# Mixed HGRN recurrence and near/far attention block with output projection

A Trainium2 kernel in raw Bass, and a series of changes to it. Each change is traced through the code, then its result is given.

The prologue normalizes and transposes 16 tiles of `x` and splits them into `u_hi` and `u_lo`. Four HGRN units then run over `HG_STEPS` and four attention units over `attention_steps`, while each unit but the last computes the next unit's values and gates in its `T` steps. PE does the matmuls and transposes into eight banks, ACT and DVE evacuate and transform them, Pool gates tiles and forms weight remainders, and SP issues the loads and stores. The arena `room` is divided by `Room` objects whose tiles overlie one another in different phases. Counting semaphores order every cross-engine access, and a last phase projects `mixed` with the output weights, adds the residual and normalizes.

## The inputs

The reference program's inputs, by name, type and shape:

~~~text
x: float32 [1, 2048, 1024]
norm_w: float32 [1, 1024]
w_in: float32 [1, 1024, 4096]
hgrn_lb_logits: float32 [2, 512]
hg_norm_w: float32 [1, 512]
w_out: float32 [1, 1024, 1024]
final_norm_w: float32 [1024]
~~~

## The kernel

This version passes the check below. Parts that the changes do not touch are left out, as marked.

~~~python
from contextlib import ExitStack
import numpy as np
import concourse.bass as bass
from concourse import mybir
F32 = mybir.dt.float32
F32R = mybir.dt.float32r
I32 = mybir.dt.int32
ALU = mybir.AluOpType
ACT = mybir.ActivationFunctionType
P = 128
SEQ, D = 2048, 1024
KT_N = D // P
TILES = SEQ // P
HG_UNITS, AT_UNITS = 4, 4
UNITS = HG_UNITS + AT_UNITS
GC = 256
PIECES = 4
OUT_GROUPS = D // GC
X_SLOTS = 4
MX_SLOTS = 4
BLOCKS = 4
BT = SEQ // BLOCKS
CH = BT // P
HD = 64
EPS = 1e-6
PARTS = 3
LEVELS = 5
FILLS = 14
MASKED = -1e30
ONE = 1
HG_STEPS = ([("P", 0), ("K", 0), ("L", 0), ("P", 1)] + [("T", t) for t in range(5)]
            + [("M", 0), ("K", 1), ("L", 1), ("P", 2), ("O", 0), ("T", 5), ("T", 6)]
            + [("M", 1), ("Z", 0), ("K", 2), ("L", 2), ("P", 3), ("O", 1), ("T", 7), ("T", 8)]
            + [("M", 2), ("Z", 1), ("K", 3), ("L", 3), ("T", 9), ("O", 2)] + [("T", t) for t in range(10, 15)]
            + [("M", 3), ("Z", 2), ("T", 15), ("O", 3), ("Z", 3)])
SPLIT_AT = {"prologue": (1, 4, 7, 10), "hgrn": (8, 10, 11, 13), "attention": (1, 4, 7, 10)}
def tiles_before(kind, b):
    return sum(k == "T" for k, _ in HG_STEPS[:HG_STEPS.index((kind, b))])
def odd_before(kind, b):
    return tiles_before(kind, b) // 2 * 2
def blocks_before(kind, tile):
    return sum(k == kind for k, _ in HG_STEPS[:HG_STEPS.index(("T", tile))])
def attention_steps(with_next):
    steps = [("X", 0, 0), ("X", 1, 0), ("Y", 0, 0), ("X", 2, 0), ("Y", 1, 0), ("X", 3, 0), ("Y", 2, 0), ("X", 4, 0),
             ("Y", 3, 0)]
    steps = [(k, i, part) for k, i, _ in steps for part in (range(PARTS) if k == "X" else (0,))]
    nxt = 0
    for i in range(TILES + 2):
        if i + 5 < TILES:
            filler = [("X", i + 5, part) for part in range(PARTS)]
        elif with_next:
            filler = [("T", nxt, part) for part in range(PARTS)]
            nxt += 1
        else:
            filler = []
        if i < TILES:
            steps.append(("G", i, 0))
        steps += filler[0:1]
        closes = i >= 2 and (i - 2) % CH == CH - 1
        if closes:
            steps.append(("E", (i - 2) // CH, 0))
            steps.append(("C", (i - 2) // CH, 0))
            steps += filler[1:2]
        if 1 <= i <= TILES:
            steps.append(("F", i - 1, 0))
        if i < TILES:
            steps.append(("N", i, 0))
        if 1 <= i <= TILES:
            steps.append(("B", i - 1, 0))
        if not closes:
            steps += filler[1:2]
        if i + 4 < TILES:
            steps.append(("Y", i + 4, 0))
        if 1 <= i <= TILES:
            steps.append(("H", i - 1, 0))
        if i < TILES:
            steps.append(("R", i, 0))
        steps += filler[2:3]
        if 1 <= i <= TILES:
            steps.append(("W", i - 1, 0))
            if (i - 1) % CH == CH - 1:
                steps.append(("D", (i - 1) // CH, 0))
    if with_next:
        steps += [("T", t, part) for t in range(nxt, TILES) for part in range(PARTS)]
    return steps
def build(nc, x, w_groups, norm_w, gate_g, lb_logits, final_w, rope, near_mask, far_mask, tri_masks, out):
    vg_dram = nc.dram_tensor("values_gates", (UNITS, SEQ, GC), F32, kind="Internal").ap()
    mixed_dram = nc.dram_tensor("mixed", (SEQ, D), F32, kind="Internal").ap()
    stat_dram = nc.dram_tensor("far_stats", (AT_UNITS, BLOCKS, BT * 4), F32, kind="Internal").ap()
    with ExitStack() as ctx:
        def sb(name, shape, dt=F32):
            return ctx.enter_context(nc.sbuf_tensor(name, shape, dt))
        def sem(name):
            return ctx.enter_context(nc.semaphore(name))
        bank = [ctx.enter_context(nc.psum_tensor(f"bank{i}", [P, 512], F32)) for i in range(8)]
        u_hi = sb("u_hi", [P, KT_N, SEQ], F32R)
        u_lo = sb("u_lo", [P, KT_N, SEQ], F32R)
        w_hi = [sb(f"w_hi{s}", [P, KT_N, GC], F32R) for s in range(2)]
        w_lo = [sb(f"w_lo{s}", [P, KT_N, GC], F32R) for s in range(2)]
        stage = [sb(f"stage{s}", [P, 2, GC]) for s in range(2)]
        ident = sb("ident", [P, P])
        vg_tile = [sb(f"vg_tile{s}", [P, GC]) for s in range(2)]
        sg_tile = [sb(f"sg_tile{s}", [P, P]) for s in range(2)]
        nw = sb("nw", [P, KT_N])
        ROOM = 14160
        room = sb("room", [P, ROOM])
        class Room:
            def __init__(self):
                self.at = 0
            def take(self, *shape):
                n = int(np.prod(shape))
                a = room[:, self.at:self.at + n]
                self.at += n
                assert self.at <= ROOM, self.at
                if len(shape) == 2:
                    a = a.rearrange("p (a b) -> p a b", a=shape[0])
                elif len(shape) == 3:
                    a = a.rearrange("p (a b c) -> p a b c", a=shape[0], b=shape[1])
                return a
# ... lines 120 to 137 left out
        p = Room()
        p.at = r.at - 2 * CH * GC - 2 * CH
        xt = [p.take(D) for _ in range(2)]
        p2 = Room()
        p2.at = (3 * P + 2 * HG_UNITS + 2 + 3 * HG_UNITS + 16 + (HG_UNITS + 1) * P + P)
        xn = [p2.take(D) for _ in range(2)]
        xsq = p2.take(D)
        un = [p2.take(KT_N, P) for _ in range(2)]
        xt += [p2.take(D) for _ in range(2)]
        ss, rstd = p2.take(TILES), p2.take(TILES)
        assert p2.at <= r.at - 2 * CH * GC - 2 * CH
        c = Room()
        c.at = r.at
        rope_at = r.at
        rope_sb = c.take(TILES, 2, HD // 2)
        a = Room()
        roped = [a.take(4, HD) for _ in range(2)]
        rtmp = a.take(4, HD)
        o_at = a.at
        kT, far_v = a.take(SEQ), a.take(TILES, P)
        near_v = a.take(8, P)
        qT = [a.take(BT) for _ in range(2)]
        p_near, p_far = a.take(2, 2 * P), a.take(2, BT)
        pT = [a.take(4, P) for _ in range(3)]
        oT_near, oT_far = a.take(BT), a.take(BT)
        gate, comb = a.take(CH, P), a.take(CH, P)
        near_m, far_m = a.take(2 * P), a.take(BT)
        st_near = [a.take(CH, 4) for _ in range(2)]
        st_far = [a.take(CH, 4) for _ in range(2)]
        st_farn = [a.take(CH, 4) for _ in range(2)]
        top, ea, eb, den, rden, wa, wb, tsum = (a.take(CH, 2) for _ in range(8))
        assert a.at <= rope_at
        o = Room()
        o.at = o_at
        mx1, mx2 = o.take(D), o.take(D)
        xr = [o.take(D) for _ in range(3)]
        mx3 = o.take(D)
        xr.append(o.take(D))
        hh = [o.take(D) for _ in range(2)]
        hsq = o.take(D)
        fw = o.take(D)
        mx = [room[:, rope_at:rope_at + D], mx1, mx2, mx3]
        ms_f, rs_f, o_half = o.take(TILES), o.take(TILES), o.take(1)
        def strip(half, k):
            return [half[:, k, s * D:(s + 1) * D] for s in range(2)]
        mT_hi = [z.rearrange("p (k t) -> p k t", k=KT_N) for z in strip(u_hi, 4)]
        mT_lo = [z.rearrange("p (k t) -> p k t", k=KT_N) for z in strip(u_lo, 4)]
        wo_hi = w_hi + [u_hi[:, g, :].rearrange("p (k c) -> p k c", k=KT_N) for g in range(2)]
        wo_lo = w_lo + [u_lo[:, g, :].rearrange("p (k c) -> p k c", k=KT_N) for g in range(2)]
        const_ready, tri_landed, lb_landed = sem("const_ready"), sem("tri_landed"), sem("lb_landed")
        lb_step, lb_ready, g_landed = sem("lb_step"), sem("lb_ready"), sem("g_landed")
        x_landed0, x_landed1, xsq_done = sem("x_landed0"), sem("x_landed1"), sem("xsq_done")
        rstd_done, xn_done, xT_done = sem("rstd_done"), sem("xn_done"), sem("xT_done")
# ... lines 191 to 227 left out
        fin_stored = [fin_stored0, fin_stored1]
        def dst_of(group_slot, part):
            return (wo_hi if part == 0 else wo_lo)[group_slot]
        def out_pieces(i, with_next):
            if with_next or not TILES - 7 <= i < TILES - 1:
                return []
            return [(2 * UNITS + 1 + z // PIECES, z % PIECES) for z in range(2 * (i - TILES + 7), 2 * (i - TILES + 8))]
        INTER = 8
        def qk_bank(i):
            return bank[7] if i in (1, 3) else bank[0]
        def vz_bank(t, beside):
            return {"prologue": (bank[7], bank[0]), "hgrn": (bank[7], bank[4]),
                    "attention": (bank[0] if t < INTER else bank[1], bank[0])}[beside][t % 2]
# ... lines 241 to 243 left out
        def _(sp):
            def after(semaphore, value):
                sp.wait_ge(semaphore, value)
                if not isinstance(value, int):
                    sp.sem_inc(passed_sp, 1)
            def load_piece(n, i):
                if not (isinstance(n, int) and 4 * n + i < 2):
                    after(lo_done, n * 4 + (i - 1))
                sp.dma_start(stage[i % 2][:, :, :],
                             w_groups[bass.ds(n, 1), :, 2 * i:2 * i + 2, :].rearrange("a p k c -> (a p) k c"))\
                    .then_inc(w_landed[i % 2], 16)
            def phase1_store(U, t):
                after(gated, U * 16 + (t + 1))
                sp.dma_start(vg_dram[bass.ds(U, 1), t * P:(t + 1) * P, :].rearrange("a t c -> (a t) c"),
                             vg_tile[t % 2][:, :]).then_inc(vg_stored[t % 2], 16)
            for counted in (q_read, f_read, kt_read, st_ready, out_done0, out_done1, lev_ready, kt_mm,
                            u_mm, osq_done, rs_done, fk_ready, o_mm, out_stored0, out_stored1, s_ready,
                            pv_mm, pt_mm, yT_mm, stat_stored, comb_done, comb_stored):
                sp.sem_inc(counted, ONE)
            sp.dma_start(nw[:, :], norm_w).then_inc(const_ready, 16)
            def load_x(t):
                sp.dma_start(xt[t % X_SLOTS], x[t * P:(t + 1) * P, :]).then_inc(x_landed[t % X_SLOTS], 16)
            load_x(0)
            load_piece(0, 0)
            load_x(1)
            load_piece(0, 1)
            sp.dma_start(lb_in, lb_logits).then_inc(lb_landed, 16)
            sp.dma_start(g_all, gate_g).then_inc(g_landed, 16)
            load_x(2)
            load_piece(0, 2)
            load_x(3)
            load_piece(0, 3)
            sp.dma_start(tri, tri_masks).then_inc(tri_landed, 16)
            sp.dma_start(rope_sb, rope).then_inc(rope_landed, 16)
            for step in range(TILES + 5):
                if step >= 5:
                    phase1_store(0, step - 5)
                if step - 3 in SPLIT_AT["prologue"]:
                    load_piece(1, SPLIT_AT["prologue"].index(step - 3))
                if step + X_SLOTS < TILES:
                    after(xn_done, step + 1)
                    load_x(step + X_SLOTS)
            with sp.Fori(0, HG_UNITS) as u:
                def load_vg(b):
                    if b == 0:
# ... lines 289 to 294 left out
                for kind, i in HG_STEPS:
# ... lines 296 to 303 left out
                    elif kind == "Z":
                        after((out_done0, out_done1)[i % 2], u * 2 + (i // 2 + 1 + ONE))
                        dst = mixed_dram[i * BT:(i + 1) * BT, bass.ds(u * P, P)]
                        sp.dma_start(dst.rearrange("(c t) n -> t c n", c=CH), vg_blk[i % 2][:, :, P:GC])\
                            .then_inc(out_stored[i % 2], 16)
                        if i < 2:
                            load_vg(i + 2)
                    elif kind == "T":
                        if i in SPLIT_AT["hgrn"]:
                            load_piece(2 * u + 3, SPLIT_AT["hgrn"].index(i))
                        phase1_store(u + 1, i)
            after(out_stored[0], HG_UNITS * 32 + ONE)
            after(out_stored[1], HG_UNITS * 32 + ONE)
            sp.dma_start(near_m, near_mask).then_inc(tab_landed, 16)
            sp.dma_start(far_m, far_mask).then_inc(tab_landed, 16)
            def load_mixed(t):
                sp.dma_start(mx[t % MX_SLOTS], mixed_dram[t * P:(t + 1) * P, :]).then_inc(mx_landed[t % MX_SLOTS], 16)
            def load_residual(t):
                sp.dma_start(xr[t % MX_SLOTS], x[t * P:(t + 1) * P, :]).then_inc(xr_landed[t % MX_SLOTS], 16)
            def attention(v, with_next):
                U = v + HG_UNITS
                T0 = v * TILES
                def load_near(g):
                    if g >= 2:
                        after(pv_mm, T0 + (4 * (g - 1) + 1 + ONE))
                    src = vg_dram[bass.ds(U, 1), g * BT:(g + 1) * BT, 0:P]
                    sp.dma_start(near_v[:, (4 * g) % 8:(4 * g) % 8 + 4, :],
                                 src.rearrange("a (c t) n -> (a t) c n", c=CH)).then_inc(nv_landed[g % 2], 16)
                def load_gate(g):
                    after(comb_stored, v * 64 + (16 * g + ONE))
                    src = vg_dram[bass.ds(U, 1), g * BT:(g + 1) * BT, P:GC]
                    sp.dma_start(gate, src.rearrange("a (c t) n -> (a t) c n", c=CH)).then_inc(gate_landed, 16)
                after(vg_stored[0], U * 128 + 128)
                after(vg_stored[1], U * 128 + 128)
# ... lines 338 to 345 left out
                for kind, i, part in attention_steps(with_next):
# ... lines 347 to 368 left out
                    elif kind == "C":
                        after(comb_done, v * 4 + (i + 1 + ONE))
                        dst = mixed_dram[i * BT:(i + 1) * BT, bass.ds(U * P, P)]
                        sp.dma_start(dst.rearrange("(c t) n -> t c n", c=CH), gate).then_inc(comb_stored, 16)
                        if i + 1 < BLOCKS:
                            load_gate(i + 1)
                        elif not with_next:
                            for t in range(MX_SLOTS):
                                load_residual(t)
                            after(comb_stored, T0 * 4 + 64 + ONE)
                            sp.dma_start(fw, final_w).then_inc(tab_landed, 16)
                    elif kind == "F":
                        for n, q in out_pieces(i, with_next):
# ... lines 382 to 389 left out
            for t in range(MX_SLOTS, TILES):
# ... lines 391 to 396 left out
                if t >= MX_SLOTS:
                    z = t - MX_SLOTS
                    after(fin_done, z + 1)
                    sp.dma_start(out[z * P:(z + 1) * P, :], hh[z % 2]).then_inc(fin_stored[z % 2], 16)
            for t in range(TILES - MX_SLOTS, TILES):
                after(fin_done, t + 1)
                sp.dma_start(out[t * P:(t + 1) * P, :], hh[t % 2]).then_inc(fin_stored[t % 2], 16)
            after(fin_stored[0], TILES // 2 * 16)
            after(fin_stored[1], TILES // 2 * 16)
        @block.tensor
        def _(pe):
            def split_matmuls(dst, lhs_hi, lhs_lo, rhs_hi, rhs_lo, tiles=range(KT_N)):
                for k in tiles:
                    nc.tensor.matmul(dst, lhs_hi(k), rhs_hi(k), start=(k == 0), stop=False)
                    nc.tensor.matmul(dst, lhs_hi(k), rhs_lo(k), start=False, stop=False)
                    last = nc.tensor.matmul(dst, lhs_lo(k), rhs_hi(k), start=False, stop=(k == KT_N - 1))
                return last
            part_tiles = [range(0, 3), range(3, 6), range(6, KT_N)]
            def phase1_part(U, t, part):
                if part == 0:
                    if t == 0:
                        pe.wait_ge(lo_done, U * 8 + 4)
                        pe.wait_ge(roped_done, U * 16 - 16 * HG_UNITS)
                    elif t < INTER:
                        pe.wait_ge(sig_done, U * 16 + t)
                    elif t == INTER:
                        pe.wait_ge(s_taken, U * 64 - (64 * HG_UNITS - 4))
                    else:
                        pe.wait_ge(sig_done, U * 16 + (t - 1))
                sl = slice(t * P, (t + 1) * P)
                last = split_matmuls(vz_bank(t, "attention")[:, 0:GC],
                                     lambda k: u_hi[:, k, sl], lambda k: u_lo[:, k, sl],
                                     lambda k: w_hi[0][:, k, :], lambda k: w_lo[0][:, k, :], part_tiles[part])
                if part == PARTS - 1:
                    last.then_inc(vz_ready, 1)
            def phase1_tile(U, t, beside):
                if t == 0:
                    pe.wait_ge(lo_done, U * 8 + 4)
                if t >= 2:
                    pe.wait_ge(sig_done, U * 16 + (t - 1))
                if beside == "hgrn" and t % 2:
                    pe.wait_ge(kt_read, U * 4 + (blocks_before("M", t) - BLOCKS + ONE))
                sl = slice(t * P, (t + 1) * P)
                last = split_matmuls(vz_bank(t, beside)[:, 0:GC],
                                     lambda k: u_hi[:, k, sl], lambda k: u_lo[:, k, sl],
                                     lambda k: w_hi[0][:, k, :], lambda k: w_lo[0][:, k, :])
                last.then_inc(vz_ready, 1)
            pe.wait_ge(const_ready, 16 + 1)
            pe.sem_inc(lev_mm, LEVELS)
            def x_transposes(t):
                pe.wait_ge(xn_done, t + 1)
                if t >= 2:
                    pe.wait_ge(un_done, t - 1)
                for k in range(KT_N):
                    last = nc.tensor.transpose(bank[1 + 2 * (t % 2) + k // 4][:, (k % 4) * P:(k % 4 + 1) * P],
                                               xn[t % 2][:, k * P:(k + 1) * P], ident[:, :])
                last.then_inc(xT_done, 1)
# ... lines 454 to 461 left out
            with pe.Fori(0, HG_UNITS) as u:
                for kind, b in HG_STEPS:
                    if kind == "P":
                        if b == 0:
                            pe.wait_ge(lo_done, u * 8 + 8)
                            pe.wait_ge(sig_done, u * 16 + 16)
                        sl = slice(b * BT, (b + 1) * BT)
                        pe.wait_ge(q_read, u * 4 + (b + ONE))
                        split_matmuls(bank[0][:, :], lambda k: w_hi[1][:, k, 0:P], lambda k: w_lo[1][:, k, 0:P],
                                      lambda k: u_hi[:, k, sl], lambda k: u_lo[:, k, sl]).then_inc(q_ready, 1)
                        pe.wait_ge(f_read, u * 4 + (b + ONE))
                        last = split_matmuls(bank[1][:, :], lambda k: w_hi[1][:, k, P:GC], lambda k: w_lo[1][:, k, P:GC],
                                             lambda k: u_hi[:, k, sl], lambda k: u_lo[:, k, sl])
                        last.then_inc(f_ready, 1)
                    elif kind == "M":
                        pe.wait_ge(lev_ready, u * 4 + (b + 1 + ONE))
                        pe.wait_ge(kt_read, u * 4 + (b + ONE))
                        pe.wait_ge(sig_done, u * 16 + (16 + odd_before("M", b)))
                        for c in range(CH):
                            last = nc.tensor.transpose(bank[4][:, c * P:(c + 1) * P], kb[:, c * P:(c + 1) * P], ident[:, :])
                        last.then_inc(kt_mm, 1)
                        for l, (ka, qa) in enumerate(level_ops):
                            pe.wait_ge(lev_read, u * (4 * LEVELS) + (b * LEVELS + l + 1))
                            for c in range(CH):
# ... lines 486 to 516 left out
            def attention(v, with_next):
                U = v + HG_UNITS
                T0 = v * TILES
                for kind, i, part in attention_steps(with_next):
                    g, j = i // CH, i % CH
                    if kind == "X":
                        if i == 0 and part == 0:
                            pe.wait_ge(lo_done, U * 8 + 8)
                            pe.wait_ge(sig_done, U * 16 + 16)
                        elif part == 0 and i != 1:
                            pe.wait_ge(roped_done, T0 + (i if i >= 5 else i - 1))
# ... lines 528 to 543 left out
                    elif kind == "G":
                        pe.wait_ge(yT_read, T0 + min(max(4 * g + 4, i + 4), TILES))
                        q = qT[g % 2]
                        lo = P if i == 0 else 0
# ... lines 548 to 611 left out
            def mixed_transposes(t):
                pe.wait_ge(mx_landed[t % MX_SLOTS], 16 * (t // MX_SLOTS + 1))
                if t >= 2:
                    pe.wait_ge(mlo_done, t - 1)
                for k in range(KT_N):
                    last = nc.tensor.transpose(bank[1 + 2 * (t % 2) + k // 4][:, (k % 4) * P:(k % 4 + 1) * P],
                                               mx[t % MX_SLOTS][:, k * P:(k + 1) * P], ident[:, :])
                last.then_inc(mT_mm, 1)
# ... lines 620 to 633 left out
        def _(act):
            def split_hi(n, i, slot):
                act.wait_ge(w_landed[i % 2], n * 32 + 16 * (i // 2 + 1))
                nc.scalar.copy(dst_of(slot, 0)[:, 2 * i:2 * i + 2, :], stage[i % 2][:, :, :]).then_inc(hi_done, 1)
            def phase1_tile(U, t, beside):
                vz = vz_bank(t, beside)
                act.wait_ge(vz_ready, U * 16 + (t + 1))
                if not (isinstance(U, int) and U == 0 and t < 2):
                    act.wait_ge(vg_stored[t % 2], U * 128 + 16 * (t // 2))
                nc.scalar.copy(vg_tile[t % 2][:, :], vz[:, 0:GC])
                nc.scalar.activation(sg_tile[t % 2][:, :], vz[:, P:GC], ACT.Sigmoid).then_inc(sig_done, 1)
                if t in SPLIT_AT[beside]:
                    if beside == "attention":
                        act.wait_ge(qk_ready, U * 16 - 16 * HG_UNITS)
                    elif beside == "hgrn":
                        act.wait_ge(f_ready, U * 4)
                    split_hi(2 * U + 1, SPLIT_AT[beside].index(t), 1)
            for step in range(TILES + 4):
                if step < TILES:
                    act.wait_ge(x_landed[step % X_SLOTS], 16 * (step // X_SLOTS + 1))
                    if step >= 1:
                        act.wait_ge(xsq_done, step)
                    nc.scalar.activation(xsq, xt[step % X_SLOTS], ACT.Square,
                                         accum_out=ss[:, step:step + 1]).then_inc(xsq_done, 1)
                t = step - 2
                if 0 <= t < TILES:
                    act.wait_ge(un_done, t + 1)
                    nc.scalar.copy(u_hi[:, :, t * P:(t + 1) * P], un[t % 2]).then_inc(uhi_done, 1)
                if step < 3:
                    for i in ((0,), (1, 2), (3,))[step]:
                        split_hi(0, i, 0)
                if step == 3:
                    act.wait_ge(lb_step, 2)
                    nc.scalar.activation(lb_in, lb_in, ACT.Exp).then_inc(lb_step, 1)
                if step >= 4:
                    phase1_tile(0, step - 4, "prologue")
            with act.Fori(0, HG_UNITS) as u:
                for kind, b in HG_STEPS:
                    if kind == "P":
                        if b == 0:
# ... lines 674 to 677 left out
                        act.wait_ge(q_read, u * 4 + (b + ONE))
                        nc.scalar.activation(sgq, bank[0][:, :], ACT.Sigmoid).then_inc(sq_done, 1)
                        if b == 0:
                            for i in (2, 3):
                                split_hi(2 * u + 2, i, 0)
                    elif kind == "K":
# ... lines 684 to 686 left out
                        nc.scalar.activation(fb, bank[1][:, :], ACT.Sigmoid)
                        nc.scalar.activation(kb, bank[1][:, :], ACT.Sigmoid, scale=-1.0).then_inc(f_read, 1)
                    elif kind == "M":
                        act.wait_ge(kt_mm, u * 4 + (b + 1 + ONE))
# ... lines 691 to 702 left out
            def attention(v, with_next):
                U = v + HG_UNITS
                T0 = v * TILES
                for kind, i, part in attention_steps(with_next):
                    g, j = i // CH, i % CH
                    if kind == "Y":
                        act.wait_ge(yT_mm, T0 + (i + 1 + ONE))
                        if i == 0:
                            act.wait_ge(s_ready, T0 * 4 + ONE)
                        elif j == 0 and g >= 2:
                            act.wait_ge(s_ready, T0 * 4 + (16 * (g - 1) + ONE))
                        nc.scalar.activation(qT[g % 2][:, j * P:(j + 1) * P], bank[1][:, 0:P], ACT.Copy, scale=-(HD ** -0.5))
                        nc.scalar.copy(kT[:, i * P:(i + 1) * P], bank[1][:, P:2 * P]).then_inc(yT_read, 1)
                    elif kind in ("N", "R"):
                        lo = P if i == 0 else 0
                        for n in ((0, 1) if kind == "N" else (2, 3)):
                            h = n % 2
                            act.wait_ge(s_taken, T0 * 4 + (4 * i + n + 1 + 4))
                            buf = p_near[:, h, lo:] if n < 2 else p_far[:, h, 0:P * (g + 1)]
                            stt = (st_near if n < 2 else st_far)[g % 2]
                            nc.scalar.activation(buf, buf, ACT.Exp, scale=-1.0, bias=stt[:, j, h:h + 1],
                                                 accum_out=stt[:, j, 2 + h:3 + h]).then_inc(e_done, 1)
                        if kind == "R" and i in (0, 3, 6, 9):
                            act.wait_ge(vz_ready, U * 16 + 16)
                            split_hi(2 * U + 2, i // 3, 0)
                    elif kind in ("F", "H"):
                        fill = v * (FILLS * 4) + (FILLS * g + 3 * j)
                        for f in ((0,) if kind == "F" else (2,)):
                            act.wait_ge(pt_mm, fill + (f + 1 + ONE))
                            if f == 0:
                                act.wait_ge(pv_mm, T0 + i + ONE)
                            act.wait_ge(pt_read, fill + (f + 2))
                            fb_ = FILLS * g + 3 * j + f
                            if f == 0 and i == 0:
                                nc.scalar.copy(pT[0][:, 1, :], bank[5 + fb_ % 2][:, P:2 * P])
                                nc.scalar.copy(pT[0][:, 3, :], bank[5 + fb_ % 2][:, 3 * P:4 * P]).then_inc(pt_read, 1)
                            else:
                                n = 4 if f == 0 else g + 1
                                nc.scalar.copy(pT[f][:, 0:n, :].rearrange("p a b -> p (a b)"),
                                               bank[5 + fb_ % 2][:, 0:n * P]).then_inc(pt_read, 1)
                    elif kind == "W":
                        act.wait_ge(pv_mm, T0 + (i + 1 + ONE))
                        if j == 0:
                            act.wait_ge(pt_mm, v * (FILLS * 4) + FILLS * g + ONE)
                        nc.scalar.copy(oT_near[:, j * P:(j + 1) * P], bank[7][:, 0:P])
                        nc.scalar.copy(oT_far[:, j::4], bank[7][:, P:2 * P]).then_inc(oT_read, 1)
                        for n, q in out_pieces(i, with_next):
                            act.wait_ge(qk_ready, T0 + TILES)
                            split_hi(n, q, n - 2 * UNITS)
                    elif kind == "D":
                        g = i
                        act.wait_ge(dve_comb, v * 4 + (g + 1))
                        nc.scalar.activation(ea, ea, ACT.Exp)
                        nc.scalar.activation(eb, eb, ACT.Exp).then_inc(exp_comb, 1)
                    elif kind == "T" and part == PARTS - 1:
                        phase1_tile(U + 1, i, "attention")
# ... lines 759 to 761 left out
            for t in range(TILES + 2):
# ... lines 763 to 770 left out
                if t >= 2:
# ... lines 772 to 774 left out
                    nc.scalar.activation(hsq, hh[t % 2], ACT.Square, accum_out=ms_f[:, t - 2:t - 1]).then_inc(hsq_done, 1)
        @block.gpsimd
        def _(pool):
            def split_lo(n, i, slot):
                pool.wait_ge(hi_done, n * 4 + (i + 1))
                nc.gpsimd.tensor_tensor(dst_of(slot, 1)[:, 2 * i:2 * i + 2, :], stage[i % 2][:, :, :],
                                        dst_of(slot, 0)[:, 2 * i:2 * i + 2, :].bitcast(F32), ALU.subtract)\
                    .then_inc(lo_done, 1)
            def phase1_tile(U, t, beside):
                pool.wait_ge(sig_done, U * 16 + (t + 1))
                z = vg_tile[t % 2][:, P:GC]
                if beside == "attention":
                    nc.gpsimd.tensor_tensor(z, z, sg_tile[t % 2][:, :], ALU.mult).then_inc(gated, 1)
                else:
                    nc.gpsimd.tensor_tensor(z, z, sg_tile[t % 2][:, :], ALU.mult).then_inc(gate_done, 1)
                    pool.wait_ge(gate_done, U * 16 + (t + 1))
                    nc.gpsimd.tensor_tensor(z, z, g_cur, ALU.mult).then_inc(gated, 1)
                if t in SPLIT_AT[beside]:
                    split_lo(2 * U + 1, SPLIT_AT[beside].index(t), 1)
            nc.gpsimd.memset(ident[:, :], 0.0).then_inc(pool_step, 1)
            nc.gpsimd.memset(half_neg, -0.5).then_inc(pool_step, 1)
            pool.wait_ge(pool_step, 2)
            nc.gpsimd.affine_select(out=ident[:, :], in_=ident[:, :], compare_op=ALU.not_equal, fill=1.0,
                                    base=0, pattern=[[-1, P]], channel_multiplier=1).then_inc(const_ready, 1)
            own = 2
            for step in range(TILES + 4):
                if step < TILES:
                    pool.wait_ge(xsq_done, step + 1)
                    nc.gpsimd.tensor_scalar(ss[:, step:step + 1], ss[:, step:step + 1], 1.0 / D, EPS,
                                            ALU.mult, ALU.add).then_inc(pool_step, 1)
                    own += 1
                    pool.wait_ge(pool_step, own)
                    nc.gpsimd.tensor_tensor(rstd[:, step:step + 1], ss[:, step:step + 1], half_neg[:, 0:1],
                                            ALU.pow).then_inc(rstd_done, 1)
                if step < 3:
                    for i in ((0,), (1, 2), (3,))[step]:
                        split_lo(0, i, 0)
                if step == 3:
                    pool.wait_ge(g_landed, 16)
                    nc.gpsimd.tensor_copy(g_cur, g_all[:, 0, :]).then_inc(pool_step, 1)
                    own += 1
                if step >= 4:
                    phase1_tile(0, step - 4, "prologue")
            pool.wait_ge(lb_ready, 1)
            with pool.Fori(0, HG_UNITS) as u:
                for kind, b in HG_STEPS:
                    if kind == "P":
                        if b == 0:
                            pool.wait_ge(fk_ready, u * 4 + ONE)
                            pool.wait_ge(gated, u * 16 + 16)
                            nc.gpsimd.tensor_copy(lb, lb_all[:, bass.ds(u, 1)])
                            nc.gpsimd.tensor_copy(omlb, omlb_all[:, bass.ds(u, 1)])
                            nc.gpsimd.tensor_copy(g_cur, g_all[:, bass.ds(u + 1, 1), :].rearrange("p a b -> p (a b)"))\
                                .then_inc(cur_ready, 1)
                            pool.wait_ge(cur_ready, u + 1)
                            for i in range(PIECES):
                                split_lo(2 * u + 2, i, 0)
                    elif kind == "K":
                        pool.wait_ge(f_read, u * 4 + (b + 1 + ONE))
                        pool.sem_inc(passed_pool, 1)
                        nc.gpsimd.tensor_scalar(fb, fb, omlb[:, 0:1], lb[:, 0:1], ALU.mult, ALU.add)
                        nc.gpsimd.tensor_scalar(kb, kb, omlb[:, 0:1], None, ALU.mult).then_inc(fk_ready, 1)
                    elif kind == "O":
                        pool.wait_ge(osq_done, u * 4 + (b + 1 + ONE))
                        if b % 2 == 0:
                            pool.wait_ge(out_done1, u * 2 + (b // 2 + ONE))
                        else:
                            pool.wait_ge(out_done0, u * 2 + (b + 1) // 2 + ONE)
                        pool.sem_inc(passed_pool, 1)
                        nc.gpsimd.tensor_scalar(rs_o, ms_o, 1.0 / P, EPS, ALU.mult, ALU.add).then_inc(rs_half, 1)
                        pool.wait_ge(rs_half, u * 4 + (b + 1))
                        nc.gpsimd.tensor_tensor(rs_o, rs_o, half_neg[:, 0:CH], ALU.pow).then_inc(rs_done, 1)
                    elif kind == "T":
                        phase1_tile(u + 1, b, "hgrn")
            def attention(v, with_next):
                U = v + HG_UNITS
                for kind, i, part in attention_steps(with_next):
                    if kind == "R" and i in (0, 3, 6, 9):
                        split_lo(2 * U + 2, i // 3, 0)
                    elif kind == "W":
                        for n, q in out_pieces(i, with_next):
                            split_lo(n, q, n - 2 * UNITS)
                    elif kind == "T" and part == PARTS - 1:
                        phase1_tile(U + 1, i, "attention")
            with pool.Fori(0, AT_UNITS - 1) as v:
                attention(v, True)
            attention(AT_UNITS - 1, False)
            pool.wait_ge(comb_stored, AT_UNITS * 64 + ONE)
            nc.gpsimd.memset(o_half, -0.5).then_inc(pool_step, 1)
            own += 1
            for t in range(TILES):
                pool.wait_ge(hsq_done, t + 1)
                nc.gpsimd.tensor_scalar(ms_f[:, t:t + 1], ms_f[:, t:t + 1], 1.0 / D, EPS, ALU.mult, ALU.add).then_inc(pool_step, 1)
                own += 1
                pool.wait_ge(pool_step, own)
                nc.gpsimd.tensor_tensor(rs_f[:, t:t + 1], ms_f[:, t:t + 1], o_half, ALU.pow).then_inc(frs_done, 1)
        @block.vector
        def _(dve):
            count = [0]
            def tick(ins):
                count[0] += 1
                ins.then_inc(dve_step, 1)
                return count[0]
            def settle(upto=None):
                dve.wait_ge(dve_step, upto or count[0])
            def restart():
                settle()
                dve.sem_clear(dve_step)
                count[0] = 0
            def tt(dst, a_, b_, op=ALU.mult):
                return nc.vector.tensor_tensor(dst, a_, b_, op)
            dve.wait_ge(const_ready, 17)
            for step in range(TILES + 2):
                t = step - 1
                if 0 <= t < TILES:
                    dve.wait_ge(xT_done, t + 1)
                    if t >= 2:
                        dve.wait_ge(ulo_done, t - 1)
                    for q in range(2):
                        last = tt(un[t % 2][:, 4 * q:4 * q + 4, :],
                                  bank[1 + 2 * (t % 2) + q][:, :].rearrange("p (k t) -> p k t", k=4),
                                  nw[:, 4 * q:4 * q + 4, None].to_broadcast([P, 4, P]))
                    last.then_inc(un_done, 1)
                if step < TILES:
                    dve.wait_ge(rstd_done, step + 1)
                    if step >= 2:
                        dve.wait_ge(xT_done, step - 1)
                    nc.vector.tensor_scalar(xn[step % 2], xt[step % X_SLOTS], rstd[:, step:step + 1], None,
                                            ALU.mult).then_inc(xn_done, 1)
                t = step - 2
                if t >= 0:
                    dve.wait_ge(uhi_done, t + 1)
                    tt(u_lo[:, :, t * P:(t + 1) * P], un[t % 2], u_hi[:, :, t * P:(t + 1) * P].bitcast(F32),
                       ALU.subtract).then_inc(ulo_done, 1)
                if step == 2:
                    dve.wait_ge(lb_landed, 16)
                    nc.vector.tensor_tensor(lb_tmp, lb_in[:, 0, :], lb_in[:, 1, :], ALU.max).then_inc(lb_step, 1)
                    dve.wait_ge(lb_step, 1)
                    nc.vector.tensor_tensor(lb_in, lb_in, lb_tmp[:, None, :].to_broadcast([P, 2, HG_UNITS]),
                                            ALU.subtract).then_inc(lb_step, 1)
                if step == 5:
                    dve.wait_ge(lb_step, 3)
                    tick(tt(lb_tmp, lb_in[:, 0, :], lb_in[:, 1, :], ALU.add))
                    settle()
                    tick(nc.vector.reciprocal(lb_tmp, lb_tmp))
                    settle()
                    tick(tt(lb_all, lb_in[:, 0, :], lb_tmp))
                    settle()
                    tick(nc.vector.tensor_scalar(lb_all, lb_all, 1e-6, 1.0 - 1e-6, ALU.max, ALU.min))
                    settle()
                    nc.vector.tensor_scalar(omlb_all, lb_all, -1.0, 1.0, ALU.mult, ALU.add).then_inc(lb_ready, 1)
            dve.wait_ge(ulo_done, TILES)
            tick(nc.vector.memset(st, 0.0))
            tick(nc.vector.memset(Rb, 1.0))
            dve.wait_ge(tri_landed, 16)
            dve.sem_inc(lev_read, 2)
            def halves(ap, h):
                v_ = ap.rearrange("p (n s h) -> p n s h", s=2, h=h)
                return v_[:, :, 0, :], v_[:, :, 1, :]
            def bc(t_ap, side, h):
                v_ = t_ap.rearrange("p (n s) -> p n s", s=2)[:, :, side]
                return v_[:, :, None].to_broadcast([P, v_.shape[1], h])
# ... lines 937 to 1057 left out
            dve.sem_inc(pt_read, 2)
            dve.wait_ge(rope_landed, 16)
            def attention(v, with_next):
                U = v + HG_UNITS
                T0 = v * TILES
                for kind, i, part in attention_steps(with_next):
# ... lines 1064 to 1140 left out
                    elif kind == "C":
# ... lines 1142 to 1147 left out
                        def v8(ap):
                            return ap.rearrange("p (n d) -> p n d", d=HD)
                        def w8(ap):
                            return ap.rearrange("p c h -> p (c h)")[:, :, None].to_broadcast([P, 2 * CH, HD])
# ... lines 1152 to 1155 left out
                        settle()
                        dve.wait_ge(pt_read, fill + 3)
                        tt(c4, v8(bank[6][:, :]), c4, ALU.add).then_inc(pt_read, 1)
                        dve.wait_ge(gate_landed, v * 64 + 16 * (g + 1))
                        dve.wait_ge(pt_read, fill + 4)
                        tt(gate, gate, comb).then_inc(comb_done, 1)
                restart()
            with dve.Fori(0, AT_UNITS - 1) as v:
                attention(v, True)
            attention(AT_UNITS - 1, False)
            for t in range(TILES + 2):
                if t < TILES:
                    dve.wait_ge(mhi_done, t + 1)
# ... lines 1169 to 1183 left out
                if t >= 2:
# ... lines 1185 to 1188 left out
                    nc.vector.scalar_tensor_tensor(out=hh[z % 2], in0=hh[z % 2], scalar=rs_f[:, z:z + 1], in1=fw,
                                                   op0=ALU.mult, op1=ALU.mult).then_inc(fin_done, 1)
def constants():
    half = HD // 2
# ... lines 1193 to 1209 left out
def kernel(x, norm_w, w_in, hgrn_lb_logits, hg_norm_w, w_out, final_norm_w):
    import concourse.bacc as bacc
    from concourse.bass_utils import run_bass_kernel_spmd
    def tiles_of(w):
        return w.reshape(KT_N, P, GC).transpose(1, 0, 2)
# ... lines 1215 to 1237 left out
    args = [nc.dram_tensor(k, a.shape, mybir.dt.from_np(a.dtype), kind="ExternalInput").ap() for k, a in arrays.items()]
    out = nc.dram_tensor("out_0", (SEQ, D), F32, kind="ExternalOutput").ap()
# ... lines 1240 to 1243 left out
~~~

## The check

Each version is built for the chip and then run in the instruction-level simulator with its race detector on. The run must end, and the outputs must be finite and agree with the reference within bounds. A version can fail by a data race (a PSUM bank conflict among them), a semaphore race, a deadlock, NaN or inf, wrong values, a read of memory that it has not written, or a refusal by the build. The simulator fills memory that was never written with NaN and refuses most reads of bytes that still belong to an earlier tile.

## Change 1, to the kernel above

~~~diff
--- before.py
+++ after.py
@@ -796,7 +796,9 @@
             pool.wait_ge(pool_step, 2)
             nc.gpsimd.affine_select(out=ident[:, :], in_=ident[:, :], compare_op=ALU.not_equal, fill=1.0,
                                     base=0, pattern=[[-1, P]], channel_multiplier=1).then_inc(const_ready, 1)
-            own = 2
+            pool.wait_ge(g_landed, 16)
+            nc.gpsimd.tensor_copy(g_cur, g_all[:, 0, :]).then_inc(pool_step, 1)
+            own = 3
             for step in range(TILES + 4):
                 if step < TILES:
                     pool.wait_ge(xsq_done, step + 1)
@@ -809,10 +811,6 @@
                 if step < 3:
                     for i in ((0,), (1, 2), (3,))[step]:
                         split_lo(0, i, 0)
-                if step == 3:
-                    pool.wait_ge(g_landed, 16)
-                    nc.gpsimd.tensor_copy(g_cur, g_all[:, 0, :]).then_inc(pool_step, 1)
-                    own += 1
                 if step >= 4:
                     phase1_tile(0, step - 4, "prologue")
             pool.wait_ge(lb_ready, 1)
~~~

The change moves the Pool engine's wait on `g_landed` and its first copy into `g_cur` from step 3 of the prologue to before the loop, starting `own` at 3. Two things are to be checked: whether the `gate_g` load is issued without needing any Pool progress beyond that wait, and whether each later `pool_step` wait still counts exactly the increments issued before it.

Ahead of `sp.dma_start(g_all, gate_g).then_inc(g_landed, 16)`, SP has the `sem_inc` loop, the `nw` load, `load_x(0)`, `load_piece(0, 0)`, `load_x(1)`, `load_piece(0, 1)` and the `lb_in` load. `load_piece` skips its `after(lo_done, ...)` when `4 * n + i < 2`, which holds for both pieces. SP's first wait, `lo_done` at 1 in `load_piece(0, 2)`, comes later. PE and DVE start on `const_ready` at 17, and Pool's share of it is raised by `affine_select`, ahead of the new wait. Pool therefore waits only for a DMA that needs nothing from Pool.

The two memsets bring `pool_step` to 2 and the copy to 3, matching `own = 3`. Step s issues increment s + 4 and waits for exactly s + 4, so every wait covers all earlier increments, the `g_cur` copy included. The first reader of `g_cur` is `phase1_tile(0, 0, "prologue")` in step 4. After 16 steps `own` is 19, equal to the former 2 + 16 + 1. Pool's `Fori` bodies never touch `pool_step`, so the `o_half` memset is increment 20 and the first final wait is 21.

Verdict: it passes the check.

Result: the version passed the check.

## Change 2, on top of change 1

~~~diff
--- before.py
+++ after.py
@@ -36,8 +36,6 @@
 SPLIT_AT = {"prologue": (1, 4, 7, 10), "hgrn": (8, 10, 11, 13), "attention": (1, 4, 7, 10)}
 def tiles_before(kind, b):
     return sum(k == "T" for k, _ in HG_STEPS[:HG_STEPS.index((kind, b))])
-def odd_before(kind, b):
-    return tiles_before(kind, b) // 2 * 2
 def blocks_before(kind, tile):
     return sum(k == kind for k, _ in HG_STEPS[:HG_STEPS.index(("T", tile))])
 def attention_steps(with_next):
@@ -102,7 +100,7 @@
         vg_tile = [sb(f"vg_tile{s}", [P, GC]) for s in range(2)]
         sg_tile = [sb(f"sg_tile{s}", [P, P]) for s in range(2)]
         nw = sb("nw", [P, KT_N])
-        ROOM = 14160
+        ROOM = 14000
         room = sb("room", [P, ROOM])
         class Room:
             def __init__(self):
@@ -146,14 +144,7 @@
         xt += [p2.take(D) for _ in range(2)]
         ss, rstd = p2.take(TILES), p2.take(TILES)
         assert p2.at <= r.at - 2 * CH * GC - 2 * CH
-        c = Room()
-        c.at = r.at
-        rope_at = r.at
-        rope_sb = c.take(TILES, 2, HD // 2)
         a = Room()
-        roped = [a.take(4, HD) for _ in range(2)]
-        rtmp = a.take(4, HD)
-        o_at = a.at
         kT, far_v = a.take(SEQ), a.take(TILES, P)
         near_v = a.take(8, P)
         qT = [a.take(BT) for _ in range(2)]
@@ -161,14 +152,15 @@
         pT = [a.take(4, P) for _ in range(3)]
         oT_near, oT_far = a.take(BT), a.take(BT)
         gate, comb = a.take(CH, P), a.take(CH, P)
+        rope_sb = a.take(TILES, 2, HD // 2)
         near_m, far_m = a.take(2 * P), a.take(BT)
+        roped = [a.take(4, HD) for _ in range(2)]
+        rtmp = a.take(4, HD)
         st_near = [a.take(CH, 4) for _ in range(2)]
         st_far = [a.take(CH, 4) for _ in range(2)]
         st_farn = [a.take(CH, 4) for _ in range(2)]
         top, ea, eb, den, rden, wa, wb, tsum = (a.take(CH, 2) for _ in range(8))
-        assert a.at <= rope_at
         o = Room()
-        o.at = o_at
         mx1, mx2 = o.take(D), o.take(D)
         xr = [o.take(D) for _ in range(3)]
         mx3 = o.take(D)
@@ -176,7 +168,7 @@
         hh = [o.take(D) for _ in range(2)]
         hsq = o.take(D)
         fw = o.take(D)
-        mx = [room[:, rope_at:rope_at + D], mx1, mx2, mx3]
+        mx = [o.take(D), mx1, mx2, mx3]
         ms_f, rs_f, o_half = o.take(TILES), o.take(TILES), o.take(1)
         def strip(half, k):
             return [half[:, k, s * D:(s + 1) * D] for s in range(2)]
@@ -476,7 +468,7 @@
                     elif kind == "M":
                         pe.wait_ge(lev_ready, u * 4 + (b + 1 + ONE))
                         pe.wait_ge(kt_read, u * 4 + (b + ONE))
-                        pe.wait_ge(sig_done, u * 16 + (16 + odd_before("M", b)))
+                        pe.wait_ge(sig_done, u * 16 + (16 + tiles_before("M", b)))
                         for c in range(CH):
                             last = nc.tensor.transpose(bank[4][:, c * P:(c + 1) * P], kb[:, c * P:(c + 1) * P], ident[:, :])
                         last.then_inc(kt_mm, 1)
@@ -648,6 +640,9 @@
                     elif beside == "hgrn":
                         act.wait_ge(f_ready, U * 4)
                     split_hi(2 * U + 1, SPLIT_AT[beside].index(t), 1)
+            act.wait_ge(lb_landed, 16)
+            act.wait_ge(lb_step, 2)
+            nc.scalar.activation(lb_in, lb_in, ACT.Exp).then_inc(lb_step, 1)
             for step in range(TILES + 4):
                 if step < TILES:
                     act.wait_ge(x_landed[step % X_SLOTS], 16 * (step // X_SLOTS + 1))
@@ -662,9 +657,6 @@
                 if step < 3:
                     for i in ((0,), (1, 2), (3,))[step]:
                         split_hi(0, i, 0)
-                if step == 3:
-                    act.wait_ge(lb_step, 2)
-                    nc.scalar.activation(lb_in, lb_in, ACT.Exp).then_inc(lb_step, 1)
                 if step >= 4:
                     phase1_tile(0, step - 4, "prologue")
             with act.Fori(0, HG_UNITS) as u:
@@ -881,6 +873,21 @@
                 count[0] = 0
             def tt(dst, a_, b_, op=ALU.mult):
                 return nc.vector.tensor_tensor(dst, a_, b_, op)
+            dve.wait_ge(lb_landed, 16)
+            nc.vector.tensor_tensor(lb_tmp, lb_in[:, 0, :], lb_in[:, 1, :], ALU.max).then_inc(lb_step, 1)
+            dve.wait_ge(lb_step, 1)
+            nc.vector.tensor_tensor(lb_in, lb_in, lb_tmp[:, None, :].to_broadcast([P, 2, HG_UNITS]),
+                                    ALU.subtract).then_inc(lb_step, 1)
+            dve.wait_ge(lb_step, 3)
+            tick(tt(lb_tmp, lb_in[:, 0, :], lb_in[:, 1, :], ALU.add))
+            settle()
+            tick(nc.vector.reciprocal(lb_tmp, lb_tmp))
+            settle()
+            tick(tt(lb_all, lb_in[:, 0, :], lb_tmp))
+            settle()
+            tick(nc.vector.tensor_scalar(lb_all, lb_all, 1e-6, 1.0 - 1e-6, ALU.max, ALU.min))
+            settle()
+            nc.vector.tensor_scalar(omlb_all, lb_all, -1.0, 1.0, ALU.mult, ALU.add).then_inc(lb_ready, 1)
             dve.wait_ge(const_ready, 17)
             for step in range(TILES + 2):
                 t = step - 1
@@ -904,23 +911,6 @@
                     dve.wait_ge(uhi_done, t + 1)
                     tt(u_lo[:, :, t * P:(t + 1) * P], un[t % 2], u_hi[:, :, t * P:(t + 1) * P].bitcast(F32),
                        ALU.subtract).then_inc(ulo_done, 1)
-                if step == 2:
-                    dve.wait_ge(lb_landed, 16)
-                    nc.vector.tensor_tensor(lb_tmp, lb_in[:, 0, :], lb_in[:, 1, :], ALU.max).then_inc(lb_step, 1)
-                    dve.wait_ge(lb_step, 1)
-                    nc.vector.tensor_tensor(lb_in, lb_in, lb_tmp[:, None, :].to_broadcast([P, 2, HG_UNITS]),
-                                            ALU.subtract).then_inc(lb_step, 1)
-                if step == 5:
-                    dve.wait_ge(lb_step, 3)
-                    tick(tt(lb_tmp, lb_in[:, 0, :], lb_in[:, 1, :], ALU.add))
-                    settle()
-                    tick(nc.vector.reciprocal(lb_tmp, lb_tmp))
-                    settle()
-                    tick(tt(lb_all, lb_in[:, 0, :], lb_tmp))
-                    settle()
-                    tick(nc.vector.tensor_scalar(lb_all, lb_all, 1e-6, 1.0 - 1e-6, ALU.max, ALU.min))
-                    settle()
-                    nc.vector.tensor_scalar(omlb_all, lb_all, -1.0, 1.0, ALU.mult, ALU.add).then_inc(lb_ready, 1)
             dve.wait_ge(ulo_done, TILES)
             tick(nc.vector.memset(st, 0.0))
             tick(nc.vector.memset(Rb, 1.0))
~~~

The change shrinks `ROOM`, repacks the attention and output tiles with `rope_sb` among them, moves the `lb` computation ahead of the prologue loops, and waits on `tiles_before` instead of `odd_before`. Two things are to be checked: whether the early `lb_landed` and `lb_step` waits can all be met, and whether no prologue or HGRN buffer uses `rope_sb`'s new bytes between its load and its last read.

SP issues the `lb_in` load behind five unwaited loads. DVE's maximum raises `lb_step` to 1 and its subtraction to 2, ACT's `Exp` waits for 2 and raises 3, and DVE waits for 3. No other engine takes part, so these waits are met.

The tiles taken from `a` before `rope_sb` sum to 11264 columns, so `rope_sb` covers 11264 to 12288. In the version it starts from, `assert a.at <= rope_at` with `a.at` 12960, and 1024 rope columns within 14160, bound `r.at` to 12960 through 13136. With `p.at = r.at - 2 * CH * GC - 2 * CH`, `xt[0]` starts between 10904 and 11080 and is 1024 wide. `rope_sb` overlies it and `xt[1]`.

SP still issues the rope load in the prologue, right after `load_piece(0, 3)`, which waits `lo_done` at 2, and the `tri` load. That count comes from ACT and Pool splits, which need no `xn` work. DVE reads `xt[0]` in the `tensor_scalar` that raises `xn_done`, and SP first waits on `xn_done` for `load_x(4)`, after the rope load. The rope DMA can overwrite `xt[0]` under that read: a data race. `load_x(4)` would later destroy the rope table too, but is issued afterwards.

Verdict: it fails with a data race.

Result: the version failed with a data race.

~~~text
RaceCondition: Single-core race (core 0)
WRITE(room) without proper synchronization with prior op READ(room) which is DVE instruction #8, but this WRITE is only synchronized with DVE instructions through #2. The current op is SDMA packets on HWDGE queue of SP (qSPDynamicHW) engines 0,1,2,3,4,5,6,7,8,9,10,11,12,13,14,15 (#12 on engine 0).
Prior Instruction I-9606 : DVE TensorScalarPtr wait:S[rstd_done]>=1 out=[dt.float32@room_set+1190:[[14000, 128], [1, 1024]]] in=[dt.float32@room_set+11042:[[14000, 128], [1, 1024]], dt.float32@room_set+8374:[[14000, 128], [1, 1]]] op0=AluOpType.mult reverse0=False op1=AluOpType.bypass reverse1=False apply_transpose=False is_tensor_scalar_addr=False is_scalar_tensor_tensor=False is_tensor_tensor_scan=False negate_second_output=False  update:S[xn_done]++1
[cut]
~~~

## Change 3, to the kernel above

~~~diff
--- before.py
+++ after.py
@@ -274,7 +274,6 @@
             load_x(3)
             load_piece(0, 3)
             sp.dma_start(tri, tri_masks).then_inc(tri_landed, 16)
-            sp.dma_start(rope_sb, rope).then_inc(rope_landed, 16)
             for step in range(TILES + 5):
                 if step >= 5:
                     phase1_store(0, step - 5)
@@ -314,6 +313,7 @@
                         phase1_store(u + 1, i)
             after(out_stored[0], HG_UNITS * 32 + ONE)
             after(out_stored[1], HG_UNITS * 32 + ONE)
+            sp.dma_start(rope_sb, rope).then_inc(rope_landed, 16)
             sp.dma_start(near_m, near_mask).then_inc(tab_landed, 16)
             sp.dma_start(far_m, far_mask).then_inc(tab_landed, 16)
             def load_mixed(t):
@@ -641,7 +641,10 @@
                 if not (isinstance(U, int) and U == 0 and t < 2):
                     act.wait_ge(vg_stored[t % 2], U * 128 + 16 * (t // 2))
                 nc.scalar.copy(vg_tile[t % 2][:, :], vz[:, 0:GC])
-                nc.scalar.activation(sg_tile[t % 2][:, :], vz[:, P:GC], ACT.Sigmoid).then_inc(sig_done, 1)
+                if beside == "attention":
+                    nc.scalar.activation(sg_tile[t % 2][:, :], vz[:, P:GC], ACT.Exp, scale=-1.0).then_inc(sig_done, 1)
+                else:
+                    nc.scalar.activation(sg_tile[t % 2][:, :], vz[:, P:GC], ACT.Sigmoid).then_inc(sig_done, 1)
                 if t in SPLIT_AT[beside]:
                     if beside == "attention":
                         act.wait_ge(qk_ready, U * 16 - 16 * HG_UNITS)
@@ -781,11 +784,12 @@
                                         dst_of(slot, 0)[:, 2 * i:2 * i + 2, :].bitcast(F32), ALU.subtract)\
                     .then_inc(lo_done, 1)
             def phase1_tile(U, t, beside):
-                pool.wait_ge(sig_done, U * 16 + (t + 1))
                 z = vg_tile[t % 2][:, P:GC]
                 if beside == "attention":
+                    pool.wait_ge(gate_done, U * 16 + (t + 1))
                     nc.gpsimd.tensor_tensor(z, z, sg_tile[t % 2][:, :], ALU.mult).then_inc(gated, 1)
                 else:
+                    pool.wait_ge(sig_done, U * 16 + (t + 1))
                     nc.gpsimd.tensor_tensor(z, z, sg_tile[t % 2][:, :], ALU.mult).then_inc(gate_done, 1)
                     pool.wait_ge(gate_done, U * 16 + (t + 1))
                     nc.gpsimd.tensor_tensor(z, z, g_cur, ALU.mult).then_inc(gated, 1)
@@ -1159,6 +1163,14 @@
                         dve.wait_ge(gate_landed, v * 64 + 16 * (g + 1))
                         dve.wait_ge(pt_read, fill + 4)
                         tt(gate, gate, comb).then_inc(comb_done, 1)
+                    elif kind == "T" and part == PARTS - 1:
+                        dve.wait_ge(sig_done, (U + 1) * 16 + (i + 1))
+                        dve.sem_inc(passed_dve, 1)
+                        settle()
+                        sg = sg_tile[i % 2][:, :]
+                        tick(nc.vector.tensor_scalar(sg, sg, 1.0, None, ALU.add))
+                        settle()
+                        nc.vector.reciprocal(sg, sg).then_inc(gate_done, 1)
                 restart()
             with dve.Fori(0, AT_UNITS - 1) as v:
                 attention(v, True)
~~~

The change issues the `rope_sb` load after the HGRN output stores, and computes the attention gate's sigmoid as an exponential followed by a vector-engine add and reciprocal. Two things are to be checked: whether the vector engine's `rope_landed` wait can be met without SP needing later vector work, and whether the `sig_done` and `gate_done` waits order every `sg_tile` and `vg_tile` access without a cycle.

The `rope_sb` load follows `after(out_stored[0], HG_UNITS * 32 + ONE)` and its twin: two `Z` stores of 16 per slot in four units, plus one, make 129. Those stores wait on HGRN outputs, and DVE's `dve.wait_ge(rope_landed, 16)` stands after its HGRN code, so SP needs no attention work first. SP has by then also passed `gated` at 80 for ("T", 15), so Pool's 80 `gate_done` increments precede attention on DVE.

ACT copies `vg_tile`, then writes `sg_tile` and raises `sig_done`. ACT is strict FIFO, as the Trainium skill's PSUM page states. DVE waits for that tile's count, adds one, settles, and its reciprocal raises `gate_done`. Pool waits for the same count, 81 for the first tile, multiplies and raises `gated`. ACT reuses a slot after `vg_stored` reaches `U * 128 + 16 * (t // 2)`, every earlier store from it.

DVE's new wait needs ACT and PE at the same list entry. ACT's `vg_stored` wait there needs DVE only at `T` entries at least two tiles back. PE's `T` waits name an earlier tile's `sig_done`, `lo_done` from Pool's splits at `R` 0, 3, 6 and 9, `roped_done` from `X` steps listed before `T` 0, or `s_taken` from score steps listed before `T` 8. All lie earlier, so no circle forms, and 1/(1 + exp(-z)) is the sigmoid.

Verdict: it passes the check.

Result: the version passed the check.
